# A change to a kernel

A Trainium2 kernel in raw Bass. Each change is traced through the code before it is run; then its result is given, and at the end why.

## The inputs

From the reference program:

~~~python
D_MODEL = 1024
BATCH = 1
SEQ = 256
DEPTH = 1
N_MOD = 6
EPS = 1e-6
GM_CHUNK = 128
GM_HEAD = 128
GM_GROUPS = D_MODEL // GM_HEAD
GM_WIDTH = GM_GROUPS * GM_HEAD
SSM_INNER = 2 * D_MODEL
SSM_HEAD_DIM = 64
SSM_HEADS = SSM_INNER // SSM_HEAD_DIM
SSM_GROUPS = 8
SSM_STATE = 128
SSM_CONV = 4
SSM_CHUNK = 128
CONV_DIM = SSM_INNER + 2 * SSM_GROUPS * SSM_STATE
D_FF = 4 * D_MODEL
IN_SIZES = (GM_WIDTH, GM_WIDTH, SSM_INNER, CONV_DIM, SSM_HEADS, D_MODEL, D_MODEL)
IN_WIDTH = sum(IN_SIZES)
DEPTH_2 = 2
N_MIXERS = 3
D_FF_2 = 2816
LN_EPS = 1e-5
DEEPNORM_ALPHA = (2 * DEPTH_2) ** 0.25
DEEPNORM_BETA = (8 * DEPTH_2) ** -0.25
A_HEADS = 8
A_HEAD_DIM = D_MODEL // A_HEADS
MOBA_BLOCK = 256
MOBA_TOPK = 3
MOBA_Q_CHUNK = 32
REL_BUCKETS = 32
REL_MAX_EXACT = REL_BUCKETS // 2
REL_MAX_DIST = 128
POOL_WINDOWS = (2, 4, 8, 16)
POOL_GROUP = D_MODEL // len(POOL_WINDOWS)
C_HEADS = 4
C_HEAD_DIM = D_MODEL // C_HEADS
C_CONV = 4
C_CHUNK = 64
_drawn_inputs = setup_inputs
def setup_inputs(seed=0):
    out = dict(first_inputs(seed))
    for name, value in second_inputs(seed + 1).items():
        if name != "x":
            out[name + "_2"] = value
    return out
def setup_inputs(seed=0):
    import zlib
    import numpy as np
    out = dict(_drawn_inputs(seed))
    spreads = {}
    factors = {'b_mod': 3.4,
     'gm_norm_w': 22.004,
     'gm_bs': 4.761,
     'conv_b': 8.0,
     'd_skip': 6.682,
     'ssm_norm_w': 6.571,
     'rel_bias_2': 4.799}
    for name, (base, spread) in spreads.items():
        noise = np.random.default_rng([zlib.crc32(name.encode()), seed]).standard_normal(out[name].shape)
        drawn = base * np.exp(spread * noise) if base else spread * noise
        out[name] = jnp.asarray(drawn.astype(out[name].dtype))
    for name, factor in factors.items():
        out[name] = (out[name] * factor).astype(out[name].dtype)
    return out
~~~

## The kernel

This version passes the check below. Parts that the changes do not touch are left out, as marked.

~~~python
import concourse.bass as bass
from concourse import mybir
from contextlib import ExitStack
F32 = mybir.dt.float32
F32R = mybir.dt.float32r
ACT = mybir.ActivationFunctionType
ALU = mybir.AluOpType
AX = mybir.AxisListType
P = 128
T = 256
TT = T // P
D = 1024
KD = D // P
CHUNK = 512
PANEL = 4 * CHUNK
BANKS = 4
RAW = 4
SPLIT = 2
EPS = 1e-6
LN_EPS = 1e-5
ALPHA = (2 * 2) ** 0.25
# ... lines 22 to 31 left out
STAGES = (
# ... lines 33 to 36 left out
    ("gu0", 8, 11, "glu"), ("down0", 22, 2, "deep"), ("qkv", 8, 6, "keep"), ("att_out", 8, 2, "deep"),
    ("gu1", 8, 11, "glu"), ("down1", 22, 2, "deep"), ("gu2", 8, 11, "glu"), ("down2", 22, 2, "deep"),
    ("pool_in", 8, 2, "keep"), ("pool_group", 2, 2, "scale"), ("pool_out", 8, 2, "deep"),
# ... lines 40 to 45 stand in the diff
    "summed": _ALL,
    "activated": ("act", "conv", "glu"),
    "posted": ("gate", "conv", "mix", "add1", "relu2", "glu", "deep", "scale"),
    "operand": ("mix", "relu2", "glu", "scale"),
}
def panels_of(stage):
    name, kb, groups, kind = stage
    return kb * groups // 4
def before(sem, stage):
    return sum(s[2] for s in STAGES[:stage] if s[3] in COUNTED[sem])
FIRST_PANEL = [sum(map(panels_of, STAGES[:n])) for n in range(len(STAGES) + 1)]
FIRST_GROUP = [sum(s[2] for s in STAGES[:n]) for n in range(len(STAGES) + 1)]
PANELS = FIRST_PANEL[-1]
COLS, _at = {}, 0
for _name, _n in (("b_mod", 48), ("gm_norm", 8), ("conv_b", 32), ("conv_w", 32 * CONV), ("ssm_norm", 16),
                  ("final", 8), ("ln_g", 48), ("ln_b", 48), ("pool_scale", 8), ("d_skip", 16)):
    COLS[_name] = _at
    _at += _n
NCOLS = _at
def two_blocks(nc, panels, x_in, c_in, cols_in, heads_in, ws_in, bs_in, wdt_in, rel_in, onehot_in, inv_in,
               skew, out):
    ctx = ExitStack()
    with ctx:
# ... lines 69 to 71 left out
        w_hi = sb("w_hi", [P, SPLIT, PANEL], F32R)
        w_lo = sb("w_lo", [P, SPLIT, PANEL], F32R)
        ev = sb("ev", [P, 2, BANKS, T])
        XS = sb("XS", [P, KD, 2, T])
        st = sb("st", [P, 4, T])
# ... lines 77 to 81 left out
        cols = sb("cols", [P, NCOLS])
        tiny = sb("tiny", [P, 2])
        mod = sb("mod", [P, 48])
        phase = ExitStack()
        H = sb("H", [P, KD, 2, T], F32R, phase)
        u_t = sb("u_t", [P, KD, T], F32, phase)
        v_t = sb("v_t", [P, KD, T], F32, phase)
        gate_a = sb("gate_a", [P, KD, T], F32, phase)
        gate_b = sb("gate_b", [P, KD, T], F32, phase)
# ... lines 91 to 137 left out
        qkv = sb("qkv", [P, 24, T], F32, attn)
# ... lines 139 to 145 left out
        PG = sb("PG", [P, KD, 2, T], F32R, pooling)
# ... lines 147 to 155 left out
        banks = ctx.enter_context(nc.psum_tensor("banks", [P, 2 * BANKS, CHUNK], F32))
        def sem(name):
            return ctx.enter_context(nc.semaphore(name))
        loaded = [sem(f"panel_loaded_{r}") for r in range(RAW)]
# ... lines 160 to 170 stand in the diff
            "y_gated y_sq y_sums y_var y_root y_f y_hi y_lo "
            "rel_loaded rel_masked rev_done rev_copied rev_stored near_loaded "
            "vt_done v_copied s_done s_biased s_max conv_tap tiny_set p_exp p_norm pt_done pt_copied o_done o_copied o_hi o_lo "
            "pool_hi pool_lo pool_f inv_loaded x_stored").split()}
        block = ctx.enter_context(nc.Block())
        xb = XS[:, :, 0, :]
        conv_w = cols[:, COLS["conv_w"]:COLS["conv_w"] + 32 * CONV].rearrange("p (g n) -> p g n", n=BANKS * CONV)
        conv_b = cols[:, COLS["conv_b"]:COLS["conv_b"] + 32].rearrange("p (g b) -> p g b", b=BANKS)
        sq = XS[:, :, 1, :]
        ev8 = ev[:, :, :, :].rearrange("p a b t -> p (a b) t")
# ... lines 181 to 187 left out
        def by_group(t):
            return t.rearrange("p (g b) t -> p g b t", b=BANKS)
# ... lines 190 to 192 left out
        def groups(eng, s, body):
            n = STAGES[s][2]
            if n >= 4 and s:
                with eng.Fori(0, n // 2) as turn:
                    body(2 * turn, 0, turn)
                    body(2 * turn + 1, 1, turn)
                if n % 2:
                    body(n - 1, 0, None)
# ... lines 201 to 206 stand in the diff
            q = FIRST_PANEL[s] + 2 * g + p + SPLIT
            place = FIRST_PANEL[s] + 2 * u + p + SPLIT
            if turn is None:
                return q, q % RAW, q % SPLIT, q // RAW
            return q, place % RAW, place % SPLIT, turn + place // RAW
        def through(s, g):
            kb = STAGES[s][1]
            return FIRST_PANEL[s] + (2 * g + 2 if kb == 8 else -(-kb * (g + 1) // 4))
        def run(eng, s, split, take_up):
# ... lines 216 to 231 stand in the diff
        def _(sp):
            sp.dma_start(cols[:, :], cols_in).then_inc(S["params_loaded"], 16)
            sp.dma_start(c_f[:, :], c_in).then_inc(S["c_loaded"], 16)
            sp.dma_start(raw[:, 0, :], panels[0]).then_inc(loaded[0], 16)
            sp.dma_start(raw[:, 1, :], panels[1]).then_inc(loaded[1], 16)
            sp.dma_start(xb, x_in).then_inc(S["x_loaded"], 16)
            for r in range(2, RAW):
                sp.dma_start(raw[:, r, :], panels[r]).then_inc(loaded[r], 16)
            def refill(n, r):
                sp.wait_ge(panel_lo, 2 * (RAW * n + r - RAW + 1))
                sp.dma_start(raw[:, r, :], panels[RAW * n + r]).then_inc(loaded[r], 16)
            with sp.Fori(1, PANELS // RAW) as n:
                for r in range(RAW):
# ... lines 245 to 253 stand in the diff
            pool.memset(ident[:, :], 0.0).then_inc(S["consts_ready"], 1)
            pool.memset(ones[:, :], 1.0).then_inc(S["consts_ready"], 1)
# ... lines 256 to 282 left out
            pool.wait_ge(panel_used, FIRST_PANEL[INDEX["out"]])
            row = HEADS * BIAS_COLS - 1
            skewed = skew.rearrange("q n -> (q n)")[P - 1:P - 1 + P * row].rearrange("(q n) -> q n", n=row)
            for h in range(HEADS):
# ... lines 287 to 305 stand in the diff
            def stage_k8(name, operand, ready=None):
                s = INDEX[name]
                def body(g, u, turn):
                    for p in range(2):
# ... lines 310 to 320 stand in the diff
                s = INDEX[name]
                for q in range(panels_of(STAGES[s])):
                    pe.wait_ge(panel_lo, 2 * (FIRST_PANEL[s] + q + 1))
# ... lines 324 to 326 left out
                    for g, chunks in parts.items():
                        k = 4 * q + chunks[0] - g * kb
                        if k == 0:
                            psum_free(s, g)
# ... lines 331 to 337 stand in the diff
                def body(g, u, turn):
                    acc = banks[:, BANKS * ((FIRST_GROUP[s] + u) % 2), :]
                    for p in range(2):
                        pe.wait_ge(panel_lo, 2 * (FIRST_PANEL[s] + 2 * g + p + 1))
                        if p == 0:
                            psum_free(s, g)
                        sl = split_slot(s, u, p)
                        for c in range(4):
                            w = slice(c * CHUNK, c * CHUNK + CHUNK)
                            pe.matmul(acc, c_r[:, 4 * p + c, :], w_hi[:, sl, w], start=p == 0 and c == 0, stop=False)
                            last = pe.matmul(acc, c_r[:, 4 * p + c, :], w_lo[:, sl, w], start=False,
                                             stop=p == 1 and c == 3)
                        last.then_inc(panel_used, 1)
                groups(pe, s, body)
            def mod_columns(rows, first, n, s):
                pe.wait_ge(summed, FIRST_GROUP[s + 1])
                for m in range(n):
                    last = pe.matmul(banks[:, 7, first + m:first + m + 1], rows[0:2, m * P:m * P + P],
                                     ones[0:2, 0:1], start=True, stop=True)
# ... lines 357 to 364 stand in the diff
                    last = pe.matmul(to, mean_w[:, :], rhs, start=m == 0, stop=m == KD - 1)
                last.then_inc(S["stat_sums"], 1)
# ... lines 367 to 376 left out
            bias_rows()
            pe.wait_ge(S["rev_copied"], HEADS)
# ... lines 379 to 386 stand in the diff
            for m in range(KD):
                if m % 4 == 0:
# ... lines 389 to 404 left out
            stage_k8("branch_gm", YA, lambda k: pe.wait_ge(S["sgu_lo"], 4))
            stage_k8("xbc", H)
            stage_k8("z", H)
            pe.wait_ge(summed, FIRST_GROUP[INDEX["mod_rest"]])
            pe.wait_ge(S["wdt_lo"], 1)
            for t in range(TT):
                acc = banks[:, 4, t * 64:t * 64 + 64]
# ... lines 412 to 474 left out
            pe.wait_ge(S["ident_r_ready"], 1)
# ... lines 476 to 486 left out
            mod_columns(mod_row2, 16, 32, INDEX["mod_rest"])
            pe.wait_ge(S["mod_ready"], 2)
# ... lines 489 to 510 stand in the diff
                    last = pe.transpose(banks[:, h // 2, (h % 2 * TT + t) * P:(h % 2 * TT + t + 1) * P],
                                        qkv[:, 16 + h, t * P:t * P + P], ident[:, :])
# ... lines 513 to 544 left out
            stage_k8("att_out", H)
            stats(norm[0], True, "att_out")
# ... lines 547 to 554 stand in the diff
            pe.wait_ge(summed, FIRST_GROUP[s])
            for m in range(KD):
                for k in range(2):
                    at = (m // 2) * CHUNK + k * T + (m % 2) * P
                    pair = PG[:, m // 2 * 2 + k, :, :].rearrange("p a t -> p (a t)")
                    acc = banks[:, BANKS * ((FIRST_GROUP[s] + m // 4) % 2) + m % 4, :]
# ... lines 561 to 563 left out
            last.then_inc(panel_used, 1)
# ... lines 565 to 569 left out
        def _(act):
            def split(q, r, sl, turn):
                act.wait_ge(loaded[r], 16 * turn + 16)
                need(act, panel_used, q - SPLIT + 1)
# ... lines 574 to 588 stand in the diff
                def take_up(s, g, G):
                    if STAGES[s][3] != "mod":
                        correction(s, g, G)
                        post(s, g, G)
                run(act, INDEX[name], split, take_up)
            def nothing(s, g, G):
                pass
            def activate_into(func, dest):
                def post(s, g, G):
                    act.wait_ge(summed, FIRST_GROUP[s] + g + 1)
                    act.activation(by_group(dest[:, :, :])[:, g, :, :], ev[:, G, :, :], func).then_inc(activated, 1)
                return post
            def v_post(s, g, G):
# ... lines 602 to 608 stand in the diff
                    last = act.activation(by_group(xbc[:, :, :])[:, g, b, :], ev[:, G, b, :], ACT.Silu,
                                          bias=conv_b[:, g, b:b + 1])
                last.then_inc(activated, 1)
            def round_into(dest, blocks=BANKS):
                view = dest[:, :, 0, :].rearrange("p (g b) t -> p g b t", b=blocks)
                def post(s, g, G):
                    act.wait_ge(posted, before("posted", s) + g + 1)
                    act.activation(view[:, g, :, :], ev[:, G, 0:blocks, :], ACT.Copy).then_inc(operand_hi, 1)
                return post
            def glu_post(s, g, G):
                act.wait_ge(summed, FIRST_GROUP[s] + g + 1)
# ... lines 620 to 628 stand in the diff
            def root(n):
# ... lines 630 to 640 stand in the diff
            act.activation(c_s[:, :], c_f[:, :], ACT.Silu).then_inc(S["c_silu"], 1)
            act.wait_ge(S["c_silu"], 1)
            act.wait_ge(S["c_zero"], 1)
            act.activation(c_r[:, :, 0], c_s[:, :], ACT.Copy).then_inc(S["c_hi"], 1)
            split(0, 0, 0, 0)
            split(1, 1, 1, 0)
# ... lines 647 to 659 stand in the diff
            stage("gate_a", activate_into(ACT.Sigmoid, gate_a))
            stage("gate_b", activate_into(ACT.Sigmoid, gate_b))
            root(1)
            for j in range(4):
                act.wait_ge(S["sgu_vt"], j + 1)
                act.activation(v_nat[:, 2 * j:2 * j + 2, :, :].rearrange("p m t d -> p (m t d)"),
                               banks[:, 1 + j, :], ACT.Copy).then_inc(S["sgu_vcopy"], 1)
# ... lines 667 to 675 left out
            act.activation(wdt_r[:, :, 0, :], wdt[:, :, :], ACT.Copy).then_inc(S["wdt_hi"], 1)
            act.activation(ea[:, :], heads[:, 1, :], ACT.Exp).then_inc(S["dt_ea"], 1)
            act.wait_ge(S["dt_raw"], 1)
            act.activation(dtv[:, 0, :, :], banks[:, 4, 0:P].rearrange("p (t a h) -> p t a h", t=TT, a=2)[:, :, 1, :],
                           ACT.Copy).then_inc(S["dt_corr"], 1)
# ... lines 681 to 685 left out
            act.activation(cum_r[:, 0, :], banks[0:32, 6, 0:T], ACT.Copy).then_inc(S["cum_hi"], 1)
            pairs = 2 * SSM_GROUPS
            for n in range(pairs + 5):
                if n < pairs and n % 2 == 0:
# ... lines 690 to 693 left out
                    act.activation(cb[:, g % 2, :], banks[:, g % 2, 0:3 * P], ACT.Copy).then_inc(S["cb_copied"], 1)
# ... lines 695 to 697 left out
                if 2 <= n < pairs + 2:
# ... lines 699 to 702 left out
                    act.activation(sq[:, m % 4, :], xbc[:, m, :], ACT.Square).then_inc(S["y_sq"], 1)
                if n >= 4 and n % 2 == 0 and n < pairs + 4:
                    g = (n - 4) // 2
                    act.wait_ge(S["y_var"], g + 1)
                    act.activation(st[:, g % 2, :], st[:, g % 2, :], ACT.Sqrt).then_inc(S["y_root"], 1)
# ... lines 708 to 711 left out
                        .then_inc(S["y_hi"], 1)
            stage("mod_rest", nothing)
# ... lines 714 to 729 stand in the diff
                stage(f"gu{i}", glu_post)
                stage(f"down{i}", squares_post)
# ... lines 732 to 739 left out
            for h in range(HEADS + 3):
# ... lines 741 to 746 left out
                if 1 <= h <= HEADS:
# ... lines 748 to 751 left out
                    act.activation(probs_t[:, m % 2, :], banks[:, 6, 0:3 * P], ACT.Copy).then_inc(S["pt_copied"], 1)
                if h >= 3:
                    m = h - 3
                    act.wait_ge(S["o_copied"], m + 1)
                    act.activation(H[:, m, 0, :], o_t[:, m % 2, :], ACT.Copy).then_inc(S["o_hi"], 1)
# ... lines 757 to 762 left out
            act.activation(PG[:, :, 0, :], pooled[:, :, :], ACT.Copy).then_inc(S["pool_hi"], 1)
# ... lines 764 to 768 left out
        def _(vec):
            steps = [0]
            def step(ins):
                steps[0] += 1
                ins.then_inc(vec_step, 1)
                vec.wait_ge(vec_step, steps[0])
            def split(q, r, sl, turn):
                for half in range(2):
                    w = slice(half * PANEL // 2, (half + 1) * PANEL // 2)
                    vec.wait_ge(panel_hi, 2 * q + half + 1)
                    vec.tensor_tensor(w_lo[:, sl, w], raw[:, r, w], w_hi[:, sl, w], ALU.subtract).then_inc(panel_lo, 1)
            def take_sum(s, g, G, dest=None):
                vec.wait_ge(corrected, before("corrected", s) + g + 1)
                to = ev[:, G, :, :] if dest is None else dest
                vec.tensor_tensor(to, banks[:, BANKS * G:BANKS * G + BANKS, 0:T], ev[:, G, :, :], ALU.add)\
# ... lines 784 to 789 stand in the diff
                        vec.wait_ge(panel_used, through(s, g))
                        vec.tensor_copy(dest[0:2, g, :], banks[0:2, BANKS * G, :]).then_inc(summed, 1)
                        return
                    take_sum(s, g, G, None if dest is None else by_group(dest[:, :, :])[:, g, :, :])
                    post(s, g, G)
                run(vec, INDEX[name], split, take_up)
            def nothing(s, g, G):
                pass
            def lo_into(dest, blocks=BANKS):
                view = dest.rearrange("p (g b) a t -> p g b a t", b=blocks)
                def post(s, g, G):
                    vec.wait_ge(operand_hi, before("operand", s) + g + 1)
                    vec.tensor_tensor(view[:, g, :, 1, :], ev[:, G, 0:blocks, :], view[:, g, :, 0, :], ALU.subtract)\
                        .then_inc(operand_lo, 1)
                return post
            def glu_post(s, g, G):
                vec.wait_ge(activated, before("activated", s) + g + 1)
                vec.scalar_tensor_tensor(ev[:, G, 0:2, :], ev[:, G, 0:2, :], 0.5, ev[:, G, 2:4, :], ALU.mult, ALU.mult)\
                    .then_inc(posted, 1)
                lo_into(HH[:, 0:22, :, :], 2)(s, g, G)
            def relu2_post(s, g, G):
                own_sum(s, g)
# ... lines 812 to 830 stand in the diff
                vec.tensor_tensor(a, a, ev[:, G, :, :], ALU.mult).then_inc(posted, 1)
            def mix_post(s, g, G):
# ... lines 833 to 835 left out
                vec.tensor_tensor(e, e, by_group(gate_a[:, :, :])[:, g, :, :], ALU.add).then_inc(posted, 1)
                lo_into(MX[:, :, :, :])(s, g, G)
            def scale_post(s, g, G):
                own_sum(s, g)
                for b in range(BANKS):
                    at = COLS["pool_scale"] + BANKS * g + b
                    last = vec.tensor_scalar(ev[:, G, b, :], ev[:, G, b, :], cols[:, at:at + 1], None, ALU.mult)
                last.then_inc(posted, 1)
                lo_into(H[:, :, :, :])(s, g, G)
            def variance(n, mean, eps, stage=None):
                vec.wait_ge(S["stat_sums"], n + 1)
                b = stat_bank(stage)
                if mean:
# ... lines 849 to 851 left out
                    vec.tensor_scalar(st[:, 1, :], st[:, 1, :], 0.0, eps, ALU.max, ALU.add).then_inc(S["stat_var"], 1)
                else:
                    vec.tensor_scalar(st[:, 1, :], banks[:, b, T:2 * T], eps, None, ALU.add).then_inc(S["stat_var"], 1)
            def inverse_root(n, mean=False):
# ... lines 856 to 883 stand in the diff
                                       cols[:, COLS["b_mod"] + first:COLS["b_mod"] + first + count], ALU.add))
                vec.tensor_scalar(mod[:, scales:scales + 8], mod[:, scales:scales + 8], 1.0, None, ALU.add)\
# ... lines 886 to 889 left out
            vec.tensor_tensor(c_r[:, :, 1], c_s[:, :], c_r[:, :, 0], ALU.subtract).then_inc(S["c_lo"], 1)
# ... lines 891 to 904 left out
            for g in range(2):
                v4 = by_group(v_t[:, :, :])[:, g, :, :]
                step(vec.tensor_tensor(v4, v4, over_blocks(st[:, 2, :]), ALU.mult))
                for b in range(BANKS):
                    m = BANKS * g + b
                    at = COLS["gm_norm"] + m
# ... lines 911 to 966 left out
            for n in range(pairs + 7):
# ... lines 968 to 977 left out
                if n < pairs:
# ... lines 979 to 981 left out
                    for r in range(2):
                        h = 2 * n + r
                        for t, (at, size) in enumerate(((0, T), (T, P))):
                            vec.tensor_scalar(decay(n)[:, 3 * P * r + at:3 * P * r + at + size],
                                              banks[:, 3 + n % 2, r * T + t * P:r * T + T],
                                              ncum[:, t, h:h + 1], 0.0, ALU.add, ALU.min).then_inc(S["seg_done"], 1)
                if 1 <= n <= pairs:
# ... lines 989 to 992 left out
                    vec.tensor_tensor(two, two, cb[:, m // 2 % 2, :].unsqueeze(1).to_broadcast([P, 2, 3 * P]),
                                      ALU.mult).then_inc(S["m_done"], 1)
                if 2 <= n <= pairs + 1:
                    m = n - 2
                    at = COLS["d_skip"] + m
# ... lines 998 to 1000 left out
                    vec.tensor_tensor(xbc[:, m, :], xbc[:, m, :], z_t[:, m, :], ALU.mult).then_inc(S["y_gated"], 1)
                if n >= 4 and n % 2 == 0 and n < pairs + 4:
                    g = (n - 4) // 2
                    vec.wait_ge(S["y_sums"], g + 1)
                    vec.tensor_scalar(st[:, g % 2, :], banks[:, 7, 0:T], EPS, None, ALU.add).then_inc(S["y_var"], 1)
                if 5 <= n < pairs + 5 and n % 2 == 1:
# ... lines 1007 to 1009 left out
                    for m in (2 * g, 2 * g + 1):
                        at = COLS["ssm_norm"] + m
                        vec.scalar_tensor_tensor(xbc[:, m, :], xbc[:, m, :], cols[:, at:at + 1], st[:, 2 + g % 2, :],
                                                 ALU.mult, ALU.mult).then_inc(S["y_f"], 1)
                if 6 <= n < pairs + 6 and n % 2 == 0:
# ... lines 1015 to 1017 left out
                    vec.tensor_tensor(YB[:, two, 1, :], xbc[:, two, :], YB[:, two, 0, :], ALU.subtract)\
                        .then_inc(S["y_lo"], 1)
# ... lines 1020 to 1031 stand in the diff
            norms = [3]
            def layer_norm(stage_name, i, last=False):
                k = norms[0]
                at = KD * i
                variance(k + 1, True, LN_EPS, stage_name)
                inverse_root(k + 1, True)
                apply_norm(k, xb, cols[:, COLS["ln_g"] + at:COLS["ln_g"] + at + KD],
                           cols[:, COLS["ln_b"] + at:COLS["ln_b"] + at + KD], True, not last)
# ... lines 1040 to 1046 stand in the diff
            vec.wait_ge(S["near_loaded"], 16 * HEADS)
            for h in range(HEADS + 4):
                if h < HEADS:
# ... lines 1050 to 1062 left out
                    vec.tensor_scalar(sm[:, h, 2:4], sm[:, h, 0:2], -1.0, None, ALU.mult).then_inc(S["s_max"], 1)
# ... lines 1064 to 1076 left out
                    vec.tensor_copy(o_t[:, m % 2, :], banks[:, 7, 0:T]).then_inc(S["o_copied"], 1)
                if h >= 4:
                    m = h - 4
# ... lines 1080 to 1086 stand in the diff
            stage("pool_in", nothing, pu)
            own_sum(INDEX["pool_in"], 1)
            src, reach = pu, 1
            for w in range(4):
# ... lines 1091 to 1093 left out
                src, reach = pw[:, w, :, :], 2 * reach
            vec.wait_ge(S["inv_loaded"], 16)
            edge = max(WINDOWS)
            for w, width in enumerate(WINDOWS):
# ... lines 1098 to 1101 left out
                                       inv[:, w, :].unsqueeze(1).to_broadcast([P, 2, edge]), ALU.mult))
                last = vec.tensor_tensor(pooled[:, b, 0:edge], pooled[:, b, 0:edge], pu[:, b, 0:edge], ALU.subtract)
            last.then_inc(S["pool_f"], 1)
# ... lines 1105 to 1111 stand in the diff
    import numpy as np
    import concourse.bacc as bacc
    from concourse.bass_utils import run_bass_kernel_spmd as launch
    f = {n: np.asarray(a) for n, a in inputs.items()}
    def chunks(w):
# ... lines 1117 to 1123 left out
    gu, down = f["ffn_w_gu_2"], f["ffn_w_down_2"]
# ... lines 1125 to 1137 left out
    cols = np.concatenate([
# ... lines 1139 to 1171 left out
~~~

## The check

Each version is built for the chip and then run in the instruction-level simulator with its race detector on. The run must end, and the outputs must be finite and agree with the reference within bounds. A version can fail by a data race, a semaphore race, a deadlock, NaN or inf, wrong values, a read of memory that it has not written, or a refusal by the build. The simulator fills memory that was never written with NaN and refuses most reads of bytes that still belong to an earlier tile.

## Change 1, to the kernel above

~~~diff
--- before.py
+++ after.py
@@ -40,6 +40,7 @@
     ("gu3", 8, 11, "glu"), ("down3", 22, 2, "deep"),
 )
 INDEX = {s[0]: n for n, s in enumerate(STAGES)}
+NORMED = ("out", "ff2", "down0", "att_out", "down1", "down2", "pool_out", "down3")
 _ALL = ("mod", "act", "gate", "conv", "mix", "add1", "relu2", "glu", "deep", "keep", "scale")
 COUNTED = {
     "corrected": _ALL[1:],
@@ -160,11 +161,12 @@
         panel_hi, panel_lo, panel_used = sem("panel_hi"), sem("panel_lo"), sem("panel_used")
         corrected, summed, activated = sem("corrected"), sem("summed"), sem("activated")
         posted, operand_hi, operand_lo = sem("posted"), sem("operand_hi"), sem("operand_lo")
+        bank_done, bank_corr, bank_sum, bank_x = (sem(f"bank_{n}") for n in ("done", "corrected", "summed", "x"))
         act_step = sem("act_step")
         vec_step = sem("vec_step")
         S = {n: sem(n) for n in (
             "x_loaded params_loaded c_loaded late_loaded consts_ready c_silu c_hi c_lo c_zero mod_cols mod_ready "
-            "squares stat_sums stat_var stat_root norm_y norm_hi norm_lo ident_r_ready "
+            "squares stat_sums stat_var stat_root norm_scaled norm_y norm_hi norm_lo norm_x ident_r_ready "
             "sgu_vn sgu_vt sgu_vcopy sgu_mix sgu_y sgu_hi sgu_lo ws_masked "
             "wdt_hi wdt_lo dt_raw dt_corr dt_y dt_exp dt_one dt_ln dt_ea dt_a cum_done cum_got cum_hi cum_lo "
             "cb_done cb_copied cb_masked xt_done xdt_done row_done seg_done exp_done m_done y_done "
@@ -201,6 +203,10 @@
             else:
                 for g in range(n):
                     body(g, g % 2, None)
+        def by_bank(s, g):
+            return STAGES[s][0] in NORMED and isinstance(g, int) and g == STAGES[s][2] - 1
+        def bank_count(s, b):
+            return (BANKS - 1) * NORMED.index(STAGES[s][0]) + b + 1
         def split_slot(s, u, p):
             return (FIRST_PANEL[s] + 2 * u + p) % SPLIT
         def ahead(s, g, u, turn, p):
@@ -216,16 +222,23 @@
             kb, n = STAGES[s][1:3]
             if kb == 8:
                 def body(g, u, turn):
-                    for p in range(2):
-                        split(*ahead(s, g, u, turn, p))
-                    take_up(s, g, (FIRST_GROUP[s] + u) % 2)
+                    split(*ahead(s, g, u, turn, 0))
+                    last = isinstance(g, int) and g == n - 1
+                    if last:
+                        take_up(s, g, (FIRST_GROUP[s] + u) % 2)
+                    split(*ahead(s, g, u, turn, 1))
+                    if not last:
+                        take_up(s, g, (FIRST_GROUP[s] + u) % 2)
                 groups(eng, s, body)
                 return
             for q in range(FIRST_PANEL[s], FIRST_PANEL[s + 1]):
                 a = q + SPLIT
+                last = q == FIRST_PANEL[s + 1] - 1
+                if last:
+                    take_up(s, n - 1, (FIRST_GROUP[s] + n - 1) % 2)
                 if a < PANELS:
                     split(a, a % RAW, a % SPLIT, a // RAW)
-                for g in range(n):
+                for g in range(n - 1):
                     if through(s, g) == q + 1:
                         take_up(s, g, (FIRST_GROUP[s] + g) % 2)
         @block.sync
@@ -245,9 +258,11 @@
                     refill(n, r)
             for q in range(PANELS // RAW * RAW, PANELS):
                 refill(q // RAW, q % RAW)
-            sp.wait_ge(S["norm_y"], KD * 9)
-            sp.dma_start(out, xb).then_inc(S["x_stored"], 16)
-            sp.wait_ge(S["x_stored"], 16)
+            for g in range(2):
+                sp.wait_ge(S["norm_x"], KD * 5 + BANKS * (g + 1))
+                half = slice(BANKS * g, BANKS * g + BANKS)
+                sp.dma_start(out[:, half, :], xb[:, half, :]).then_inc(S["x_stored"], 16)
+            sp.wait_ge(S["x_stored"], 32)
         @block.gpsimd
         def _(pool):
             pool.memset(c_r[:, :, :].bitcast(F32), 0.0).then_inc(S["c_zero"], 1)
@@ -287,19 +302,31 @@
                 pool.dma_start(near[:, h, :], skewed[:, h * BIAS_COLS:h * BIAS_COLS + T]).then_inc(S["near_loaded"], 16)
             pool.wait_ge(panel_used, FIRST_PANEL[INDEX["ff1"]])
             pool.dma_start(inv[:, :, :], inv_in).then_inc(S["inv_loaded"], 16)
+            for i in range(5):
+                for m in range(KD):
+                    pool.wait_ge(S["norm_lo"], KD * (3 + i) + m + 1)
+                    at = COLS["ln_b"] + KD * i + m
+                    pool.tensor_scalar(xb[:, m, :], xb[:, m, :], cols[:, at:at + 1], None, ALU.add)\
+                        .then_inc(S["norm_x"], 1)
         @block.tensor
         def _(pe):
-            def products(group_u, panel_slot, operand, k, starts, stops, banks_of=range(BANKS), chunks=range(4)):
-                for b in banks_of:
+            def products(group_u, panel_slot, operand, k, starts, stops, chunks=range(4), ready=None, each=None):
+                order = [(b, c) for b in range(BANKS) for c in chunks]
+                if ready is not None:
+                    order.sort(key=lambda bc: bc[1])
+                for b, c in order:
                     acc = banks[:, BANKS * group_u + b, :]
-                    for c in chunks:
-                        at = c * CHUNK + b * P
-                        kk = k + c - chunks[0]
-                        pair = operand[:, kk, :, :].rearrange("p a t -> p (a t)")
-                        pe.matmul(acc, w_hi[:, panel_slot, at:at + P], pair,
-                                  start=starts and c == chunks[0], stop=False)
-                        last = pe.matmul(acc[:, 0:T], w_lo[:, panel_slot, at:at + P], pair[:, 0:T],
-                                         start=False, stop=stops and c == chunks[-1])
+                    at = c * CHUNK + b * P
+                    kk = k + c - chunks[0]
+                    if ready is not None and b == 0:
+                        ready(kk + 1)
+                    pair = operand[:, kk, :, :].rearrange("p a t -> p (a t)")
+                    pe.matmul(acc, w_hi[:, panel_slot, at:at + P], pair,
+                              start=starts and c == chunks[0], stop=False)
+                    last = pe.matmul(acc[:, 0:T], w_lo[:, panel_slot, at:at + P], pair[:, 0:T],
+                                     start=False, stop=stops and c == chunks[-1])
+                    if each is not None and b < BANKS - 1 and c == chunks[-1]:
+                        last.then_inc(each, 1)
                 return last
             def psum_free(s, g):
                 need(pe, summed, FIRST_GROUP[s] + g - 1)
@@ -310,11 +337,22 @@
                         pe.wait_ge(panel_lo, 2 * (FIRST_PANEL[s] + 2 * g + p + 1))
                         if p == 0:
                             psum_free(s, g)
-                        if ready is not None and isinstance(g, int) and g == 0:
-                            ready(4 * p + 4)
-                        products((FIRST_GROUP[s] + u) % 2, split_slot(s, u, p), operand, 4 * p, p == 0, p == 1)\
+                        first = isinstance(g, int) and g == 0
+                        products((FIRST_GROUP[s] + u) % 2, split_slot(s, u, p), operand, 4 * p, p == 0, p == 1,
+                                 ready=ready if first else None, each=bank_done if p and by_bank(s, g) else None)\
                             .then_inc(panel_used, 1)
-                groups(pe, s, body)
+                n = STAGES[s][2]
+                if ready is None or n < 4:
+                    groups(pe, s, body)
+                    return
+                body(0, 0, None)
+                with pe.Fori(0, (n - 1) // 2) as turn:
+                    body(2 * turn + 1, 1, turn)
+                    body(2 * turn + 2, 0, turn)
+                if n % 2 == 0:
+                    body(n - 1, 1, None)
+            def norm_block(n):
+                return lambda k: pe.wait_ge(S["norm_lo"], KD * n + k)
             def operand_of(name, blocks):
                 return lambda k: pe.wait_ge(operand_lo, before("operand", INDEX[name]) + -(-k // blocks))
             def stage_long(name, operand, kb, ready):
@@ -331,7 +369,8 @@
                         if g == 0:
                             ready(k + len(chunks))
                         last = products((FIRST_GROUP[s] + g) % 2, (FIRST_PANEL[s] + q) % SPLIT, operand, k,
-                                        k == 0, k + len(chunks) == kb, chunks=chunks)
+                                        k == 0, k + len(chunks) == kb, chunks=chunks,
+                                        each=bank_done if k + len(chunks) == kb and by_bank(s, g) else None)
                     last.then_inc(panel_used, 1)
             def stage_mod(name):
                 s = INDEX[name]
@@ -357,8 +396,7 @@
                 last.then_inc(S["mod_cols"], 1)
             def stats(n, mean, stage=None):
                 for m in range(KD):
-                    if m % 4 == 0:
-                        pe.wait_ge(S["squares"], 2 * n + m // 4 + 1)
+                    pe.wait_ge(S["squares"], KD * n + m + 1)
                     rhs = XS[:, m, :, :].rearrange("p a t -> p (a t)") if mean else sq[:, m, :]
                     b = stat_bank(stage)
                     to = banks[:, b, :] if mean else banks[:, b, T:2 * T]
@@ -379,8 +417,8 @@
             pe.wait_ge(S["c_lo"], 1)
             stage_mod("mod_norm")
             mod_columns(mod_row, 0, 16, INDEX["mod_norm"])
-            pe.wait_ge(S["norm_lo"], 2)
-            for name in ("u", "v", "gate_a", "gate_b"):
+            stage_k8("u", H, norm_block(0))
+            for name in ("v", "gate_a", "gate_b"):
                 stage_k8(name, H)
             pe.wait_ge(summed, FIRST_GROUP[INDEX["branch_gm"]])
             stats(1, False)
@@ -489,22 +527,17 @@
             stage_long("branch_ssm", YB, 16, lambda k: pe.wait_ge(S["y_lo"], k // 2))
             stage_k8("out", MX, operand_of("branch_ssm", 4))
             stats(2, False, "out")
-            pe.wait_ge(S["norm_lo"], 4)
-            stage_k8("ff1", H)
+            stage_k8("ff1", H, norm_block(1))
             stage_long("ff2", HH, 32, operand_of("ff1", 4))
             stats(3, False, "ff2")
             norm = [4]
-            def normed():
-                pe.wait_ge(S["norm_lo"], 2 * (norm[0] - 1))
             def feed_forward(i):
-                normed()
-                stage_k8(f"gu{i}", H)
+                stage_k8(f"gu{i}", H, norm_block(norm[0] - 2))
                 stage_long(f"down{i}", HH, 22, operand_of(f"gu{i}", 2))
                 stats(norm[0], True, f"down{i}")
                 norm[0] += 1
             feed_forward(0)
-            normed()
-            stage_k8("qkv", H)
+            stage_k8("qkv", H, norm_block(norm[0] - 2))
             pe.wait_ge(summed, FIRST_GROUP[INDEX["att_out"]])
             for h in range(HEADS):
                 for t in range(TT):
@@ -547,8 +580,7 @@
             norm[0] += 1
             feed_forward(1)
             feed_forward(2)
-            normed()
-            stage_k8("pool_in", H)
+            stage_k8("pool_in", H, norm_block(norm[0] - 2))
             s = INDEX["pool_group"]
             pe.wait_ge(S["pool_lo"], 1)
             pe.wait_ge(panel_lo, 2 * (FIRST_PANEL[s] + 1))
@@ -574,15 +606,33 @@
                 for half in range(2):
                     w = slice(half * PANEL // 2, (half + 1) * PANEL // 2)
                     act.activation(w_hi[:, sl, w], raw[:, r, w], ACT.Copy).then_inc(panel_hi, 1)
+            def square(s, g, b):
+                if b < BANKS - 1:
+                    act.wait_ge(bank_x, bank_count(s, b))
+                else:
+                    act.wait_ge(posted, before("posted", s) + g + 1)
+                act.activation(sq[:, BANKS * g + b, :], xb[:, BANKS * g + b, :], ACT.Square).then_inc(S["squares"], 1)
             def correction(s, g, G):
                 kind = STAGES[s][3]
-                act.wait_ge(panel_used, through(s, g))
                 if kind in ("gate", "conv", "add1", "deep"):
                     need(act, posted, before("posted", s) + g - 1)
                 elif kind in COUNTED["operand"]:
                     need(act, operand_lo, before("operand", s) + g - 1)
                 elif kind == "keep":
                     need(act, summed, FIRST_GROUP[s] + g - 1)
+                if by_bank(s, g):
+                    for b in range(BANKS):
+                        if b < BANKS - 1:
+                            act.wait_ge(bank_done, bank_count(s, b))
+                        else:
+                            act.wait_ge(panel_used, through(s, g))
+                        act.activation(ev[:, G, b, :], banks[:, BANKS * G + b, T:CHUNK], ACT.Copy)\
+                            .then_inc(bank_corr if b < BANKS - 1 else corrected, 1)
+                        if b:
+                            square(s, g, b - 1)
+                    square(s, g, BANKS - 1)
+                    return
+                act.wait_ge(panel_used, through(s, g))
                 act.activation(ev[:, G, :, :], banks[:, BANKS * G:BANKS * G + BANKS, T:CHUNK], ACT.Copy)\
                     .then_inc(corrected, 1)
             def stage(name, post):
@@ -602,7 +652,7 @@
                 activate_into(ACT.Gelu_apprx_tanh, v_t)(s, g, G)
                 act.wait_ge(activated, before("activated", s) + g + 1)
                 act.activation(by_group(sq)[:, g, :, :], by_group(v_t[:, :, :])[:, g, :, :], ACT.Square)\
-                    .then_inc(S["squares"], 1)
+                    .then_inc(S["squares"], BANKS)
             def conv_post(s, g, G):
                 act.wait_ge(posted, before("posted", s) + g + 1)
                 for b in range(BANKS):
@@ -620,9 +670,11 @@
                 act.activation(ev[:, G, 0:2, :], ev[:, G, 0:2, :], ACT.Silu).then_inc(activated, 1)
                 round_into(HH, 2)(s, g, G)
             def squares_post(s, g, G):
+                if by_bank(s, g):
+                    return
                 act.wait_ge(posted, before("posted", s) + g + 1)
                 act.activation(by_group(sq)[:, g, :, :], by_group(xb)[:, g, :, :], ACT.Square)\
-                    .then_inc(S["squares"], 1)
+                    .then_inc(S["squares"], BANKS)
             act.wait_ge(S["tiny_set"], 1)
             def load_table(func):
                 act.activation(tiny[:, 1:2], tiny[:, 0:1], func).then_inc(act_step, 1)
@@ -630,11 +682,14 @@
                 load_table(ACT.Sqrt)
                 act.wait_ge(S["stat_var"], n + 1)
                 act.activation(st[:, 1, :], st[:, 1, :], ACT.Sqrt).then_inc(S["stat_root"], 1)
-            def norm_rounded(k, src):
-                for g in range(2):
-                    act.wait_ge(S["norm_y"], KD * k + BANKS * (g + 1))
-                    act.activation(by_group(H[:, :, 0, :])[:, g, :, :], by_group(src)[:, g, :, :], ACT.Copy)\
-                        .then_inc(S["norm_hi"], 1)
+            def norm_rounded(k, src, bias):
+                for m in range(KD):
+                    act.wait_ge(S["norm_y"], KD * k + m + 1)
+                    if bias is None:
+                        ins = act.activation(H[:, m, 0, :], src[:, m, :], ACT.Copy)
+                    else:
+                        ins = act.activation(H[:, m, 0, :], src[:, m, :], ACT.Identity, bias=bias[:, m:m + 1])
+                    ins.then_inc(S["norm_hi"], 1)
             act.wait_ge(S["consts_ready"], 7)
             act.activation(ident_r[:, :], ident[0:32, 0:32], ACT.Copy).then_inc(S["ident_r_ready"], 1)
             act.wait_ge(S["c_loaded"], 16)
@@ -647,13 +702,13 @@
             act.wait_ge(S["x_loaded"], 16)
             for g in range(2):
                 act.activation(by_group(sq)[:, g, :, :], by_group(xb)[:, g, :, :], ACT.Square)\
-                    .then_inc(S["squares"], 1)
+                    .then_inc(S["squares"], BANKS)
             root(0)
             for h in range(HEADS):
                 act.wait_ge(S["rev_done"], h + 1)
                 act.activation(rev[:, h, :], banks[:, 1 + h % 2, :], ACT.Copy).then_inc(S["rev_copied"], 1)
             stage("mod_norm", nothing)
-            norm_rounded(0, ev8)
+            norm_rounded(0, ev8, mod[:, 0:8])
             stage("u", activate_into(ACT.Gelu_apprx_tanh, u_t))
             stage("v", v_post)
             act.wait_ge(S["rev_stored"], 16)
@@ -714,16 +769,17 @@
             stage("branch_ssm", round_into(MX))
             stage("out", squares_post)
             root(2)
-            norm_rounded(1, ev8)
+            norm_rounded(1, ev8, mod[:, 24:32])
             stage("ff1", round_into(HH))
             stage("ff2", squares_post)
             root(3)
-            norm_rounded(2, xb)
+            norm_rounded(2, xb, None)
             norms = [3]
             def layer_norm(last=False):
                 root(norms[0] + 1)
                 if not last:
-                    norm_rounded(norms[0], xb)
+                    at = COLS["ln_b"] + KD * (norms[0] - 3)
+                    norm_rounded(norms[0], xb, cols[:, at:at + KD])
                 norms[0] += 1
             def feed_forward(i, last=False):
                 load_table(ACT.Silu)
@@ -784,6 +840,19 @@
                     .then_inc(summed, 1)
             def own_sum(s, g):
                 vec.wait_ge(summed, FIRST_GROUP[s] + g + 1)
+            def bank_post(s, g, G, b, new_x):
+                last = b == BANKS - 1
+                e = ev[:, G, b, :]
+                if last:
+                    vec.wait_ge(corrected, before("corrected", s) + g + 1)
+                else:
+                    vec.wait_ge(bank_corr, bank_count(s, b))
+                vec.tensor_tensor(e, banks[:, BANKS * G + b, 0:T], e, ALU.add).then_inc(summed if last else bank_sum, 1)
+                if last:
+                    own_sum(s, g)
+                else:
+                    vec.wait_ge(bank_sum, bank_count(s, b))
+                new_x(BANKS * g + b, e).then_inc(posted if last else bank_x, 1)
             def stage(name, post, dest=None):
                 def take_up(s, g, G):
                     if STAGES[s][3] == "mod":
@@ -812,19 +881,27 @@
                 vec.scalar_tensor_tensor(ev[:, G, :, :], ev[:, G, :, :], 0.0, ev[:, G, :, :], ALU.max, ALU.mult)\
                     .then_inc(posted, 1)
                 lo_into(HH[:, :, :, :])(s, g, G)
-            def deep_post(s, g, G):
-                own_sum(s, g)
-                x = by_group(xb)[:, g, :, :]
-                vec.scalar_tensor_tensor(x, x, ALPHA, ev[:, G, :, :], ALU.mult, ALU.add).then_inc(posted, 1)
-            def add_gated(col):
-                def post(s, g, G):
+            def deep_x(m, e):
+                return vec.scalar_tensor_tensor(xb[:, m, :], xb[:, m, :], ALPHA, e, ALU.mult, ALU.add)
+            def gated_x(col):
+                def new_x(m, e):
+                    return vec.scalar_tensor_tensor(xb[:, m, :], e, mod[:, col + m:col + m + 1], xb[:, m, :],
+                                                    ALU.mult, ALU.add)
+                return new_x
+            def stage_x(name, new_x, biased=0):
+                def take_up(s, g, G):
+                    if biased:
+                        vec.wait_ge(S["norm_x"], KD * biased)
+                    if by_bank(s, g):
+                        for b in range(BANKS):
+                            bank_post(s, g, G, b, new_x)
+                        return
+                    take_sum(s, g, G)
                     own_sum(s, g)
                     for b in range(BANKS):
-                        m = BANKS * g + b
-                        last = vec.scalar_tensor_tensor(xb[:, m, :], ev[:, G, b, :], mod[:, col + m:col + m + 1],
-                                                        xb[:, m, :], ALU.mult, ALU.add)
+                        last = new_x(BANKS * g + b, ev[:, G, b, :])
                     last.then_inc(posted, 1)
-                return post
+                run(vec, INDEX[name], split, take_up)
             def gate_post(s, g, G):
                 own_sum(s, g)
                 a = by_group(gate_a[:, :, :])[:, g, :, :]
@@ -856,28 +933,36 @@
                 vec.wait_ge(S["stat_root"], n + 1)
                 step(vec.reciprocal(st[:, 2, :], st[:, 1, :]))
                 if mean:
-                    step(vec.tensor_tensor(st[:, 3, :], st[:, 0, :], st[:, 2, :], ALU.mult))
+                    step(vec.scalar_tensor_tensor(st[:, 3, :], st[:, 0, :], -1.0, st[:, 2, :], ALU.mult, ALU.mult))
             def over_blocks(row):
                 return row.unsqueeze(1).to_broadcast([P, BANKS, T])
             def apply_norm(k, dest, scale, bias, mean, operand=True):
-                def lo(g):
-                    vec.wait_ge(S["norm_hi"], 2 * k + g + 1)
-                    vec.tensor_tensor(H[:, BANKS * g:BANKS * g + BANKS, 1, :], dest[:, BANKS * g:BANKS * g + BANKS, :],
-                                      H[:, BANKS * g:BANKS * g + BANKS, 0, :], ALU.subtract).then_inc(S["norm_lo"], 1)
-                for g in range(2):
-                    e = ev[:, g, :, :]
-                    step(vec.tensor_tensor(e, by_group(xb)[:, g, :, :], over_blocks(st[:, 2, :]), ALU.mult))
-                    if g and operand:
-                        lo(0)
-                    if mean:
-                        step(vec.tensor_tensor(e, e, over_blocks(st[:, 3, :]), ALU.subtract))
-                    for b in range(BANKS):
-                        m = BANKS * g + b
-                        vec.tensor_scalar(dest[:, m, :], ev[:, g, b, :], scale[:, m:m + 1],
-                                          0.0 if bias is None else bias[:, m:m + 1], ALU.mult, ALU.add)\
-                            .then_inc(S["norm_y"], 1)
-                if operand:
-                    lo(1)
+                def scaled(m):
+                    vec.scalar_tensor_tensor(dest[:, m, :], xb[:, m, :], scale[:, m:m + 1], st[:, 2, :], ALU.mult,
+                                             ALU.mult).then_inc(S["norm_scaled" if mean else "norm_y"], 1)
+                def centred(m):
+                    vec.wait_ge(S["norm_scaled"], KD * (k - 3) + m + 1)
+                    vec.scalar_tensor_tensor(dest[:, m, :], st[:, 3, :], scale[:, m:m + 1], dest[:, m, :], ALU.mult,
+                                             ALU.add).then_inc(S["norm_y"], 1)
+                def lo(m):
+                    vec.wait_ge(S["norm_hi"], KD * k + m + 1)
+                    if bias is None:
+                        ins = vec.tensor_tensor(H[:, m, 1, :], dest[:, m, :], H[:, m, 0, :], ALU.subtract)
+                    else:
+                        ins = vec.scalar_tensor_tensor(H[:, m, 1, :], dest[:, m, :], bias[:, m:m + 1], H[:, m, 0, :],
+                                                       ALU.add, ALU.subtract)
+                    ins.then_inc(S["norm_lo"], 1)
+                def biased(m):
+                    vec.wait_ge(S["norm_y"], KD * k + m + 1)
+                    vec.tensor_scalar(dest[:, m, :], dest[:, m, :], bias[:, m:m + 1], None, ALU.add)\
+                        .then_inc(S["norm_x"], 1)
+                for m in range(KD + 2):
+                    if m < KD:
+                        scaled(m)
+                    if mean and 1 <= m <= KD:
+                        centred(m - 1)
+                    if m >= 2:
+                        (lo if operand else biased)(m - 2)
             def mod_taken(n, first, count, scales):
                 vec.wait_ge(S["mod_cols"], n)
                 step(vec.tensor_tensor(mod[:, first:first + count], banks[:, 7, first:first + count],
@@ -1020,12 +1105,12 @@
             stage("mod_rest", None, mod_row2[:, :].rearrange("p (g n) -> p g n", n=CHUNK))
             mod_taken(2, 16, 32, 32)
             stage("branch_ssm", mix_post)
-            stage("out", add_gated(16))
+            stage_x("out", gated_x(16))
             variance(2, False, EPS, "out")
             inverse_root(2)
             apply_norm(1, ev8, mod[:, 32:40], mod[:, 24:32], False)
             stage("ff1", relu2_post)
-            stage("ff2", add_gated(40))
+            stage_x("ff2", gated_x(40))
             variance(3, False, EPS, "ff2")
             inverse_root(3)
             apply_norm(2, xb, cols[:, COLS["final"]:COLS["final"] + KD], None, False)
@@ -1040,7 +1125,7 @@
                 norms[0] += 1
             def feed_forward(i, ln, last=False):
                 stage(f"gu{i}", glu_post)
-                stage(f"down{i}", deep_post)
+                stage_x(f"down{i}", deep_x, norms[0] - 3)
                 layer_norm(f"down{i}", ln, last)
             feed_forward(0, 0)
             stage("qkv", nothing, qkv)
@@ -1080,7 +1165,7 @@
                     vec.wait_ge(S["o_hi"], m + 1)
                     vec.tensor_tensor(H[:, m, 1, :], o_t[:, m % 2, :], H[:, m, 0, :], ALU.subtract)\
                         .then_inc(S["o_lo"], 1)
-            stage("att_out", deep_post)
+            stage_x("att_out", deep_x, norms[0] - 3)
             layer_norm("att_out", 1)
             feed_forward(1, 2)
             feed_forward(2, 3)
@@ -1105,7 +1190,7 @@
             vec.wait_ge(S["pool_hi"], 1)
             vec.tensor_tensor(PG[:, :, 1, :], pooled[:, :, :], PG[:, :, 0, :], ALU.subtract).then_inc(S["pool_lo"], 1)
             stage("pool_group", scale_post)
-            stage("pool_out", deep_post)
+            stage_x("pool_out", deep_x, norms[0] - 3)
             layer_norm("pool_out", 4)
             feed_forward(3, 5, last=True)
 def kernel(**inputs):
~~~

### Trace

1. Hunks in order.
   - NORMED added; semaphores bank_done, bank_corr, bank_sum, bank_x, norm_scaled, norm_x added.
   - by_bank and bank_count added: three bank increments per normed stage.
   - run: the last group's take_up moves ahead of the last split, both in the kb == 8 body and in the panel loop.
   - sync: the output is stored in two halves on norm_x.
   - gpsimd: adds ln_b to xb[:, m, :] for five norms.
   - PE: products gains `ready` and `each`; stage_k8 peels group 0; stats waits per block on squares.
   - ACT: square, per-bank correction, norm_rounded per block with a bias.
   - vec: bank_post, stage_x, apply_norm per block; callers changed to match.

2. NORMED counts. down0 to down3, att_out and pool_out have two groups and stay outside Fori, and g is an int. The last group is g = 1. bank_count for down0 (index 2) is 7, 8, 9 for b = 0, 1, 2, and att_out continues at 10. PE emits three bank_done per stage, since `b < BANKS - 1`, so the counts agree. The rows of out and ff2 in STAGES are left out.

3. run with kb == 8. Can take_up starve the split that follows it? For att_out, g = 1 uses stage panels 2 and 3. They were split ahead in body 0, because `ahead` adds SPLIT. take_up's panel_used wait therefore needs nothing from split p = 1. With gu0, n = 11, the remainder body(10, 0, None) has an int g and follows the same order; panels 20 and 21 were split on the last Fori trip. This order cannot stall.

4. run with kb != 8 and 22 blocks (down0): 11 panels, n = 2. through(s, 0) is 6 panels in, so take_up(0) runs at the sixth panel. At the eleventh, last is true and take_up(1) runs, then the split; `range(n - 1)` holds only g = 0, whose condition is false there. The order is 0, then 1, and all eleven panels were already split.

5. The same loop with `("pool_group", 2, 2, "scale")`. panels_of gives 2 * 2 // 4 = 1 panel. The loop has one trip, q = FIRST_PANEL[s], and last is true on it. `take_up(s, n - 1, ...)` therefore runs first, with g = 1. Then `for g in range(n - 1)` tests g = 0: through(s, 0) = FIRST_PANEL[s] + -(-2 * 1 // 4) = FIRST_PANEL[s] + 1 = q + 1, so take_up(s, 0) runs second. The old loop took 0 and then 1. The groups are now taken in reverse order on whichever engine uses run. Do the waits tolerate that?

6. Vector side: `stage("pool_group", scale_post)`. Write B for the base of each count. take_up(s, 1) enters take_sum, which waits `corrected` >= B + g + 1 = B + 2. Nothing on this queue goes further until two corrections have landed.

7. ACT side. take_up runs correction and then post. correction(s, 1) has kind "scale", in COUNTED["operand"]: the need is operand_lo >= B + 0, already met. It waits panel_used for the one panel. PE ends its pool_group loop over all m with one panel_used increment, so that wait passes. One activation then raises corrected to B + 1. pool_group is not in NORMED, so this is the whole-group path.

8. Next on ACT is the post for g = 1. Its calling line (764 to 768) is left out. What must it do? scale_post ends with `lo_into(H[:, :, :, :])`, which waits operand_hi >= B + 2 for g = 1, and operand_hi is incremented by the ACT rounding function round_into. That function waits `posted` >= before + g + 1 = B + 2 before its activation. posted is raised by scale_post on the vector queue, which is itself stopped at corrected >= B + 2.

9. The cycle: vector waits for the second corrected; ACT gives that only in take_up(s, 0), after post(s, 1); post(s, 1) waits posted = B + 2, which vector cannot reach. Even the first posted increment is missing. Could a hidden ACT post that does not wait break the cycle? Even if vector passed take_sum, `own_sum` in scale_post would want two summed increments for g = 1, of which vector can have given only one, and after it lo_into would want two operand_hi increments. Vector stops again. The cycle rests on the printed `round_into` and `scale_post`. No other engine increments corrected or posted for this stage in the printed lines.

10. Does the kernel reach pool_group? pool_in has kb = 8 and is unaffected by the reversal. Earlier long stages have more than one panel per group, as in step 4. The branch_ssm waits follow the same rule: take_up(s, n - 1) runs only on the last panel, and with kb = 16 each group spans four panels, so earlier groups fall on earlier panels.

11. Per-bank drain, for down0 g = 1. ACT waits bank_done 7, copies bank b = 0 and gives bank_corr. Vector waits bank_corr 7, adds, gives bank_sum, waits for it, writes xb[:, 4, :] and gives bank_x. ACT squares block b - 1 after bank_x. For b = 3 the chain uses panel_used, corrected, summed and posted. PE meanwhile writes a different bank, and the Trainium skill's PSUM page says engines on different banks do not collide. The chain is sound.

12. Norm counts. norm_lo rises 8 per norm from k = 0, so `KD * (3 + i) + m + 1` on gpsimd follows the vector read of xb[:, m, :] for norm 3 + i, and that read follows ACT's rounding through norm_hi. stage_x waits norm_x >= 8 * biased before xb is next rewritten: 8 at att_out, 40 at down3. The final norm adds its eight on vector after 40, so SP's 44 and 48 match. The gpsimd operands are all in SBUF.

13. stage_k8 peel: for gu, n = 11, group 0 then five trips give 1 to 10; for qkv, n = 6, group 0, two trips give 1 to 4, then body(5, 1, None). With ready, the chunk-major order starts each bank at its own c = 0, so accumulation per bank is kept. The squares counts are BANKS for a whole group and 1 per block, reaching 8 per norm, as stats wants.

14. Ranking. The reversed order in pool_group stops ACT and vector on each other on every schedule; PE, SP and gpsimd then wait behind them. The places examined before it closed by their counts. The forecast is a deadlock at pool_group, before pool_out and the final norm.

Verdict before the run: it deadlocks (chance of passing: 3 in 100).

### Result

The version deadlocked.

~~~text
DeadlockException: Deadlock detected!
simulate(): machine quiescent with 26 timeline(s) still parked — deadlock:
  core 0 I-11122: parked on SemWait { wait: SyncWait { sync_type: semaphore, id: 107, ant_name: Some("corrected"), wait_mode: sem_ge_imm, wait_value: Some(87), wait_reg: None }, receive_overhead_ns: 7 }
  core 0 I-11495: parked on SemWait { wait: SyncWait { sync_type: semaphore, id: 105, ant_name: Some("panel_lo"), wait_mode: sem_ge_reg, wait_value: None, wait_reg: Some("SP_tmp_78") }, receive_overhead_ns: 0 }
  core 0 I-237: parked on SemWait { wait: SyncWait { sync_type: semaphore, id: 137, ant_name: Some("norm_lo"), wait_mode: sem_ge_imm, wait_value: Some(57), wait_reg: None }, receive_overhead_ns: 35 }
[cut]
~~~

## Trying a fix

Steps 5 to 9 found this fault. `corrected` 87 matches vector in `take_sum` for `pool_group` group 1, given likely base 85; `norm_lo` 57 is gpsimd at i = 4, m = 0, downstream. The repair must take groups in ascending order before the last split.

~~~diff
--- before.py
+++ after.py
@@ -236,9 +236,11 @@
                 last = q == FIRST_PANEL[s + 1] - 1
                 if last:
-                    take_up(s, n - 1, (FIRST_GROUP[s] + n - 1) % 2)
+                    for g in range(n):
+                        if through(s, g) == q + 1:
+                            take_up(s, g, (FIRST_GROUP[s] + g) % 2)
                 if a < PANELS:
                     split(a, a % RAW, a % SPLIT, a // RAW)
                 for g in range(n - 1):
-                    if through(s, g) == q + 1:
+                    if not last and through(s, g) == q + 1:
                         take_up(s, g, (FIRST_GROUP[s] + g) % 2)
         @block.sync
~~~

`pool_group` now takes group 0, then group 1, once each, before the split. Both groups need only its one panel, split during `pool_in`, so the later split starves nobody. Longer stages finish only their last group on the last panel, so their order is unchanged. The new risk is a fault in `pool_out`, `down3` or the final norm, which the first run never reached; their bank and `norm_x` counts agree, so a pass is likely. Chance of passing: 90 in 100.

The patched version passed the check.

The run confirms that `pool_group` passes with its groups in order and that nothing after it fails; the patched version was not run on a chip. The patch cures the fault and keeps the early last take-up, giving up no part of the change. "must take groups in ascending order before the last split" asks too much: the split may come first, as in the earlier loop, at the cost of that early take-up for this stage. The base of 85 rests on left-out rows of `STAGES`.

## Why change 1 failed

The rule comes from the code: a count of `g + 1` stands for group `g` alone only where the groups are taken in ascending order. Taken first, group 1 waits for both increments; where the producer waits for an answer on group 1 before it gives the second, neither side moves. Before the change, `for g in range(n)` took every group that a panel completed in that order, also where one panel completed both. A chip would also hang (not run): the cycle lies in the order of the waits in the ACT and vector programs, not in timing.

The trace in hindsight. Steps 5 and 7 hold and decided it, with the wait of step 6. Recounted: down0's bank counts 7 to 9, norm_x 44 and 48, and the peeled trips for 11 and 6 groups hold. Step 8 rested on the left-out ACT call for pool_group, and the cycle named in step 9 on `round_into` being that post, though not its stop at `own_sum`; the printed message confirms the vector side, not the ACT wait. The patched version passes with the per-bank drain and norm counts of steps 11 to 13 unchanged, so the simulator did not object to them.

To carry over. When a loop's last item is hoisted to the start of its trip, check every stage whose last trip also serves earlier items: here a single-panel stage reversed its groups, against thresholds that count groups in ascending order.
